# A change to a kernel

A Trainium2 kernel in Tile for eight cores. Each change is traced through the code before it is run; then its result is given, and at the end why.

## The inputs

From the reference program:

~~~python
D_MODEL = 1024
BATCH = 1
SEQ = 1024
DEPTH = 1
D_CONV = D_MODEL
CONV_K = 3
HEAD_DIM = 64
N_HEADS = 16
N_KV_HEADS = 4
GROUP = N_HEADS // N_KV_HEADS
D_ATTN = N_HEADS * HEAD_DIM
D_KV = N_KV_HEADS * HEAD_DIM
WINDOW = 128
BLOCK = 128
ROT_DIM = HEAD_DIM // 4
ROPE_THETA = 500000.0
ATTN_SCALE = 1.0 / math.sqrt(HEAD_DIM)
NEG_INF = -1e30
D_FF = ((8 * D_MODEL // 3 + 255) // 256) * 256
EPS = 1e-5
IN_WIDTHS = (D_CONV, D_CONV, D_CONV, D_ATTN, D_KV, D_KV, D_MODEL, D_MODEL)
N_IN = sum(IN_WIDTHS)
SPLIT_POINTS = tuple(int(v) for v in np.cumsum(IN_WIDTHS)[:-1])
kernel_name = "hybrid_gated_conv_swa_sink_block"
_drawn_inputs = setup_float32
def setup_float32(seed: int = 0) -> dict:
    key = jax.random.key(0)
    ks = jax.random.split(key, 13)
    f32 = jnp.float32
    def w(k, shape, fan_in):
        return jax.random.normal(k, shape, f32) * (fan_in ** -0.5)
    def gain(k, shape):
        return 1.0 + 0.05 * jax.random.normal(k, shape, f32)
    return {
        "x": jax.random.normal(ks[0], (BATCH, SEQ, D_MODEL), f32),
        "g_mix": gain(ks[1], (DEPTH, D_MODEL)),
        "w_in": w(ks[2], (DEPTH, D_MODEL, N_IN), D_MODEL),
        "conv_w": w(ks[3], (DEPTH, CONV_K, D_CONV), CONV_K),
        "attn_sinks": 0.5 * jax.random.normal(ks[4], (DEPTH, N_HEADS), f32),
        "w_conv_out": w(ks[5], (DEPTH, D_CONV, D_MODEL), D_CONV),
        "w_attn_out": w(ks[6], (DEPTH, D_ATTN, D_MODEL), D_ATTN),
        "w_o": w(ks[7], (DEPTH, D_MODEL, D_MODEL), D_MODEL),
        "g_ffn": gain(ks[8], (DEPTH, D_MODEL)),
        "w_gate_up": w(ks[9], (DEPTH, D_MODEL, 2 * D_FF), D_MODEL),
        "w_down": w(ks[10], (DEPTH, D_FF, D_MODEL), D_FF),
        "g_final": gain(ks[11], (D_MODEL,)),
    }
def setup_float32(seed=0):
    import zlib
    import numpy as np
    out = dict(_drawn_inputs(seed))
    spreads = {}
    factors = {'attn_sinks': 8.0}
    for name, (base, spread) in spreads.items():
        noise = np.random.default_rng([zlib.crc32(name.encode()), seed]).standard_normal(out[name].shape)
        drawn = base * np.exp(spread * noise) if base else spread * noise
        out[name] = __import__('jax').numpy.asarray(drawn.astype(out[name].dtype))
    for name, factor in factors.items():
        out[name] = (out[name] * factor).astype(out[name].dtype)
    return out
def setup_inputs():
    return {k: jnp.asarray(v).astype(jnp.bfloat16) for k, v in setup_float32(0).items()}
~~~

## The kernel

This version passes the check below.

~~~python
import math
import numpy as np
import ml_dtypes
from concourse import mybir, bass
from concourse.libnrt import (
    PhysicalAddress,
    get_dma_mask_from_physical,
    logical_to_physical_core_id,
)
AF = mybir.ActivationFunctionType
ALU = mybir.AluOpType
BF = mybir.dt.bfloat16
F32 = mybir.dt.float32
EPS = 1e-5
DFF = 2816
HF = DFF // 2
NT = HF // 128
def input_shard_spec():
    return {}
def _tables():
    cst0 = np.zeros((128, 384), np.float32)
    cst0[:, 256:384] = np.roll(np.eye(128), 64, axis=1)
    cst0[:, 0:128] = np.eye(128)
    for b in (0, 64):
        for i in range(8):
            cst0[b + 8 + i, 128 + b + i] = -1.0
            cst0[b + i, 128 + b + 8 + i] = 1.0
    cst1 = np.zeros((8, 128, 1288), np.float32)
    inv = 500000.0 ** (-np.arange(0, 16, 2, dtype=np.float32) / 16)
    q = np.arange(128)[:, None]
    j = np.arange(256)[None, :]
    rel = q + 128 - j
    ok = (rel >= 0) & (rel < 128)
    for c in range(8):
        g = c // 2
        pos = np.arange(384, dtype=np.float32) + (256 * g - 128)
        pos = np.maximum(pos, 0)
        ang = pos[None, :] * inv[:, None]
        cst1[c, :, 0:384] = 1.0
        for b in (0, 64):
            cst1[c, b : b + 8, 0:384] = np.cos(ang)
            cst1[c, b + 8 : b + 16, 0:384] = np.cos(ang)
            cst1[c, b : b + 8, 384:768] = np.sin(ang)
            cst1[c, b + 8 : b + 16, 384:768] = np.sin(ang)
        okA = ok & ((j >= 128) | (g > 0))
        cst1[c, :, 768:1024] = np.where(okA, 0.0, -1e30)
        cst1[c, :, 1024:1280] = np.where(ok, 0.0, -1e30)
        cst1[c, :, 1280:1288] = 1.0 if g > 0 else 0.0
    bf = ml_dtypes.bfloat16
    return cst0.astype(bf), cst1.reshape(8 * 128, 1288).astype(bf)
def kernel(tc, ins, outs):
    nc = tc.nc
    out = outs[0]
    cst0_np, cst1_np = _tables()
    cst0_d = nc.inline_tensor(cst0_np, name="cst0_tab")
    cst1_d = nc.inline_tensor(cst1_np, name="cst1_tab")
    pid = nc.sync.partition_id()
    h = pid % 2
    row0 = (pid // 2) * 256
    SYNC = mybir.DependencyInfo(mybir.DependencyClass.Sync, mybir.DependencyReason.DATA)
    loads = []
    DEPTH = 2
    def load(dst, src):
        d = nc.sync.dma_start(out=dst, in_=src)
        if len(loads) >= DEPTH:
            tc.add_manual_dep(d.ins, loads[-DEPTH].ins.name, SYNC, reason="queue depth")
        loads.append(d)
        return d
    import contextlib
    with contextlib.ExitStack() as st:
        pool = st.enter_context(tc.sbuf_pool(name="sb", bufs=1))
        rot = st.enter_context(tc.sbuf_pool(name="rot", bufs=2))
        w8p = st.enter_context(tc.sbuf_pool(name="w8p", bufs=11))
        psp = st.enter_context(tc.tile_pool(name="ps", bufs=8, space=bass.MemoryType.PSUM))
        def ps(dtype=F32):
            n = 512 if dtype == F32 else 1024
            return psp.tile([128, n], dtype, name="pst", tag="ps")
        def sb(shape, dtype=BF, name=None):
            return pool.tile(shape, dtype, name=name)
        def w8(shape):
            return w8p.tile(shape, BF, name="w8", tag="w8")
        attF = sb([128, 8, 128], name="attF")
        cyF = sb([128, 8, 128], name="cyF")
        gcF = sb([128, 8, 128], name="gcF")
        gaF = sb([128, 8, 128], name="gaF")
        xp = sb([128, 8, 128], name="xp")
        rsp = sb([128, 128], F32, name="rsp")
        rz = sb([128, 1024], name="rz")
        outF = sb([128, 8, 1024], name="outF")
        ones = sb([128, 8], name="ones")
        nc.gpsimd.memset(ones[:], 1.0)
        onesf = sb([128, 128], F32, name="onesf")
        nc.gpsimd.memset(onesf[:], 1.0)
        sq = sb([128, 8, 128], name="sq")
        zz = sq[:, 0:4, :].rearrange("p a b -> p (a b)")
        nc.vector.memset(zz, 0.0)
        za = sb([128, 1], F32, name="za")
        nc.scalar.activation(za[:], zz[:, 0:1], AF.Exp)
        pw = ps()
        for _ in range(8):
            nc.tensor.matmul(pw[:], lhsT=zz[:, 0:128], rhs=zz, start=True, stop=True)
        nhalf = sb([128, 128], F32, name="nhalf")
        nc.gpsimd.memset(nhalf[:], -0.5)
        cst0 = sb([128, 384], name="cst0")
        nc.scalar.dma_start(out=cst0[:], in_=cst0_d[:, :])
        ident = cst0[:, 0:128]
        perm = cst0[:, 128:256]
        swap = cst0[:, 256:384]
        gfin = sb([128, 1024], name="gfin")
        nc.scalar.dma_start(out=gfin[:], in_=ins["g_final"][:].partition_broadcast(128))
        vec = sb([16, 128], name="vec")
        vecc = sb([12, 128], name="vecc")
        nc.scalar.dma_start(out=vec[0:8, :], in_=ins["g_mix"][0].rearrange("(a b) -> a b", b=128))
        nc.scalar.dma_start(out=vec[8:16, :], in_=ins["g_ffn"][0].rearrange("(a b) -> a b", b=128))
        X = ins["x"][0]
        xA = sb([128, 1024], name="xA")
        xB = sb([128, 1024], name="xB")
        xH = sb([128, 1024], name="xH")
        load(xA[:], X[bass.ds(row0, 128), :])
        load(xB[:], X[bass.ds(row0 + 128, 128), :])
        for k in range(3):
            nc.sync.dma_start(
                out=vecc[4 * k : 4 + 4 * k, :],
                in_=ins["conv_w"][0][k, bass.ds(h * 512, 512)].rearrange("(a b) -> a b", b=128),
            )
        W = ins["w_in"][0].rearrange("(k p) n -> p k n", p=128)
        def seg(name, off, size, pieces):
            t = w8([128, 8, size]) if size == 512 else sb([128, 8, size], name=name)
            w = size // pieces
            def go(i):
                load(t[:, :, i * w : (i + 1) * w], W[:, :, bass.ds(h * size + (off + i * w), w)])
            return t, go
        wq, go_q = seg("wq", 3072, 512, 1)
        wk, go_k = seg("wk", 4096, 128, 1)
        wv, go_v = seg("wv", 4352, 128, 1)
        wcx, go_cx = seg("wcx", 2048, 512, 2)
        wcc, go_cc = seg("wcc", 1024, 512, 2)
        wcb, go_cb = seg("wcb", 0, 512, 2)
        wgc, go_gc = seg("wgc", 4608, 512, 2)
        wga, go_ga = seg("wga", 5632, 512, 2)
        for k0 in (0, 4):
            load(wq[:, k0 : k0 + 4, :], W[:, k0 : k0 + 4, bass.ds(h * 512 + 3072, 512)])
        load(xH[:], X[bass.ds((row0 + 896) % 1024, 128), :])
        go_k(0)
        go_v(0)
        cst1 = sb([128, 1288], name="cst1")
        load(cst1[:], cst1_d[bass.ds(pid * 128, 128), :])
        sinkb = sb([128, 8], name="sinkb")
        nc.sync.dma_start(
            out=sinkb[:], in_=ins["attn_sinks"][0, bass.ds(h * 8, 8)].partition_broadcast(128)
        )
        for i in range(2):
            go_cx(i)
            go_cc(i)
            go_cb(i)
        for i in range(2):
            go_gc(i)
        for i in range(2):
            go_ga(i)
        def mid_w(name):
            src = ins[name][0].rearrange("(k p) n -> p k n", p=128)
            res = []
            for half in range(2):
                t = w8([128, 4, 1024])
                for e in range(2):
                    k0 = half * 4 + e * 2
                    load(t[:, 2 * e : 2 * e + 2, :], src[:, k0 : k0 + 2, :])
                res.append(t)
            return lambda k, lo, n: res[k // 4][:, k % 4, lo : lo + n]
        Wc = mid_w("w_conv_out")
        Wa = mid_w("w_attn_out")
        xO = sb([128, 1024], name="xO")
        load(xO[:], X[bass.ds(pid * 128, 128), :])
        Wo = mid_w("w_o")
        GU = ins["w_gate_up"][0].rearrange("(k p) n -> p k n", p=128)
        gus = [[], []]
        for c0, w in ((0, 512), (512, 512), (1024, 384)):
            ts = [w8([128, 8, w]) for _ in range(2)]
            for lo in range(0, w, 256):
                n = min(256, w - lo)
                for e in range(2):
                    load(ts[e][:, :, lo : lo + n], GU[:, :, bass.ds(h * HF + (e * DFF + c0 + lo), n)])
            for e in range(2):
                gus[e].append(ts[e])
        Wg = lambda k, i: gus[0][i // 4][:, k, (i % 4) * 128 : (i % 4) * 128 + 128]
        Wu = lambda k, i: gus[1][i // 4][:, k, (i % 4) * 128 : (i % 4) * 128 + 128]
        wd_s = ins["w_down"][0]
        wds = []
        late = []
        for i0, n in ((0, 4), (4, 4), (8, 3)):
            t = w8([128, n, 1024])
            for e in range(0, n, 2):
                m = min(2, n - e)
                late.append(load(
                    t[:, e : e + m, :],
                    wd_s[bass.ds(h * HF + (i0 + e) * 128, m * 128), :].rearrange("(k p) n -> p k n", p=128),
                ))
            wds.append(t)
        Wd = lambda i, c: wds[i // 4][:, i % 4, c * 512 : (c + 1) * 512]
        pt = ps(BF)
        nc.tensor.transpose(pt[:, 0:16], vec[:, :], ident[0:16, 0:16])
        gv = sb([128, 16], F32, name="gv")
        nc.vector.tensor_copy(gv[:], pt[:, 0:16])
        hT = sb([128, 8, 384], name="hT")
        rstd = {}
        def rms(n, xt):
            ms = sb([128, 1], F32, name=f"ms{n}")
            junk = rot.tile([128, 1024], BF, name="junk", bufs=1)
            if n == 1:
                nc.vector.tensor_tensor_reduce(
                    out=junk[:], in0=xt[:], in1=xt[:], scale=1.0 / 1024, scalar=0.0,
                    op0=ALU.mult, op1=ALU.add, accum_out=ms[:],
                )
            else:
                nc.scalar.activation(junk[:], xt[:], AF.Square, scale=1.0 / 32, accum_out=ms[:])
            rs = sb([128, 1], F32, name=f"rs{n}")
            nc.gpsimd.tensor_scalar(ms[:], ms[:], EPS, None, op0=ALU.add)
            nc.gpsimd.tensor_tensor(rs[:], ms[:], nhalf[:, 0:1], op=ALU.pow)
            dg = sb([128, 128], name=f"dg{n}")
            nc.vector.tensor_scalar(dg[:], ident, rs[:], None, op0=ALU.mult)
            rstd[n] = dg
        def turn(n, xt, col):
            dg = rstd[n]
            for hf in range(2):
                p = ps()
                pv = p[:].rearrange("p (a b) -> p a b", b=128)
                for kk in range(4):
                    k = hf * 4 + kk
                    nc.tensor.matmul(
                        pv[:, kk, :], lhsT=xt[:, k * 128 : (k + 1) * 128], rhs=dg[:],
                        start=True, stop=True,
                    )
                if hf == 0:
                    nc.vector.tensor_tensor(
                        hT[:, 0:4, col : col + 128], pv,
                        gv[:, 0:4].unsqueeze(2).to_broadcast([128, 4, 128]), op=ALU.mult,
                    )
                else:
                    for kk in range(4):
                        nc.scalar.mul(hT[:, 4 + kk, col : col + 128], pv[:, kk, :], gv[:, 4 + kk : 5 + kk])
        rms(0, xA)
        rms(1, xB)
        turn(0, xA, 128)
        turn(1, xB, 256)
        qr = sb([128, 4, 256], name="qr")
        kr = sb([128, 384], name="kr")
        vb = sb([128, 3, 128], name="vb")
        C = cst1[:, 0:384]
        S = cst1[:, 384:768]
        def rope(dst, src, lo, n):
            p2 = ps()
            nc.tensor.matmul(p2[:, 0:n], lhsT=perm, rhs=src, start=True, stop=True)
            t2 = rot.tile([128, 384], BF, name="ropet")
            nc.vector.tensor_tensor(t2[:, 0:n], p2[:, 0:n], S[:, lo : lo + n], op=ALU.mult)
            nc.vector.tensor_tensor(dst, src, C[:, lo : lo + n], op=ALU.mult)
            nc.vector.tensor_tensor(dst, dst, t2[:, 0:n], op=ALU.add)
        qbs = []
        for j in range(4):
            p = ps()
            for k in range(8):
                nc.tensor.matmul(
                    p[:, 0:256],
                    lhsT=wq[:, k, j * 128 : (j + 1) * 128],
                    rhs=hT[:, k, 128:384], start=(k == 0), stop=(k == 7),
                )
            qb = sb([128, 256], name=f"qb{j}")
            nc.scalar.copy(qb[:], p[:, 0:256])
            qbs.append(qb)
            if j == 0:
                rms(2, xH)
            if j == 2:
                turn(2, xH, 0)
        p = ps()
        for k in range(8):
            nc.tensor.matmul(p[:, 0:384], lhsT=wk[:, k, :], rhs=hT[:, k, :], start=(k == 0), stop=(k == 7))
        kb = sb([128, 384], name="kb")
        nc.scalar.mul(kb[:], p[:, 0:384], 0.125)
        p = ps()
        for r in range(3):
            for k in range(8):
                nc.tensor.matmul(
                    p[:, r * 128 : (r + 1) * 128], lhsT=hT[:, k, r * 128 : (r + 1) * 128],
                    rhs=wv[:, k, :], start=(k == 0), stop=(k == 7),
                )
        nc.scalar.mul(vb[:].rearrange("p a b -> p (a b)"), p[:, 0:384], 0.5)
        rope(kr[:], kb[:], 0, 384)
        for j in range(4):
            rope(qr[:, j, :], qbs[j][:], 128, 256)
        pt = ps(BF)
        nc.tensor.transpose(pt[:, 0:12], vecc[:, :], ident[0:12, 0:12])
        cvw = sb([128, 12], F32, name="cvw")
        nc.vector.tensor_copy(cvw[:], pt[:, 0:12])
        ks = sb([128, 384], name="ks")
        p = ps()
        nc.tensor.matmul(p[:, 0:384], lhsT=swap, rhs=kr[:], start=True, stop=True)
        nc.scalar.copy(ks[:], p[:, 0:384])
        sinkf = sb([128, 8], F32, name="sinkf")
        nc.vector.tensor_copy(sinkf[:], sinkb[:])
        flag = sb([128, 1], F32, name="flag")
        nc.vector.tensor_copy(flag[:], cst1[:, 1280:1281])
        att = sb([128, 2, 4, 128], name="att")
        cy = sb([128, 2, 4, 128], name="cy")
        gcs = sb([128, 2, 4, 128], name="gcs")
        gas = sb([128, 2, 4, 128], name="gas")
        def attn_scores(j):
            mx = rot.tile([128, 4], F32, name="mx", bufs=4)
            res = []
            for e in range(2):
                p = ps()
                lo = 64 * e
                for b in range(2):
                    nc.tensor.matmul(
                        p[:, b * 256 : (b + 1) * 256],
                        lhsT=qr[lo : lo + 64, j, b * 128 : (b + 1) * 128],
                        rhs=(kr if e == j // 2 else ks)[lo : lo + 64, b * 128 : b * 128 + 256],
                        start=True, stop=True,
                    )
                tt = rot.tile([128, 2, 256], F32, name="tt", bufs=3)
                sk = sinkf[:, 2 * j + e : 2 * j + e + 1]
                for b in range(2):
                    nc.vector.tensor_tensor_reduce(
                        out=tt[:, b, :], in0=p[:, b * 256 : (b + 1) * 256],
                        in1=cst1[:, 768 + 256 * b : 1024 + 256 * b], scale=1.0, scalar=sk,
                        op0=ALU.add, op1=ALU.max, accum_out=mx[:, 2 * e + b : 2 * e + b + 1],
                    )
                res.append(tt)
            ngm = rot.tile([128, 4], F32, name="ngm", bufs=4)
            nc.vector.tensor_scalar(ngm[:], mx[:], -1.0, None, op0=ALU.mult)
            es = rot.tile([128, 4], F32, name="es", bufs=4)
            nc.vector.tensor_tensor(
                es[:].rearrange("p (e b) -> p e b", e=2),
                ngm[:].rearrange("p (e b) -> p e b", e=2),
                sinkf[:, 2 * j : 2 * j + 2].unsqueeze(2).to_broadcast([128, 2, 2]),
                op=ALU.add,
            )
            pr = rot.tile([128, 4, 256], BF, name="pr", bufs=4)
            sm = rot.tile([128, 4], F32, name="sm", bufs=4)
            for e in range(2):
                for b in range(2):
                    i = 2 * e + b
                    nc.scalar.activation(
                        pr[:, i, :], res[e][:, b, :], AF.Exp, bias=ngm[:, i : i + 1], scale=1.0,
                        accum_out=sm[:, i : i + 1],
                    )
            nc.scalar.activation(es[:], es[:], AF.Exp)
            nc.vector.tensor_tensor(sm[:], sm[:], es[:], op=ALU.add)
            nc.vector.reciprocal(sm[:], sm[:])
            for i in range(4):
                if i % 2:
                    nc.scalar.mul(pr[:, i, :], pr[:, i, :], sm[:, i : i + 1])
                else:
                    nc.vector.tensor_scalar(pr[:, i, :], pr[:, i, :], sm[:, i : i + 1], None, op0=ALU.mult)
            return pr
        def attn_turn(pr):
            p = ps(BF)
            for i in range(4):
                for kb_ in range(2):
                    n = 2 * i + kb_
                    nc.tensor.transpose(
                        p[:, n * 128 : (n + 1) * 128], pr[:, i, kb_ * 128 : (kb_ + 1) * 128], ident
                    )
            pT = rot.tile([128, 8, 128], BF, name="pT")
            nc.vector.tensor_copy(pT[:].rearrange("p a b -> p (a b)"), p[:])
            return pT
        def attn_out(j, pT):
            o = ps()
            for e in range(2):
                lo = 64 * e
                for b in range(2):
                    for kb_ in range(2):
                        nc.tensor.matmul(
                            o[lo : lo + 64, b * 128 : (b + 1) * 128],
                            lhsT=vb[:, b + kb_, 64 * (j // 2) : 64 * (j // 2) + 64],
                            rhs=pT[:, 4 * e + 2 * b + kb_, :],
                            start=(kb_ == 0), stop=(kb_ == 1),
                        )
            nc.scalar.copy(att[:, :, j, :], o[:, 0:256].rearrange("p (b r) -> p b r", b=2))
        def conv(t):
            cs = slice(t * 128, (t + 1) * 128)
            pcx, pcc, pcb = ps(), ps(), ps()
            for w, p, lo in ((wcx, pcx, 126), (wcc, pcc, 126), (wcb, pcb, 128)):
                for k in range(8):
                    nc.tensor.matmul(
                        p[:, 0 : 384 - lo], lhsT=w[:, k, cs], rhs=hT[:, k, lo:384],
                        start=(k == 0), stop=(k == 7),
                    )
            cxs = rot.tile([128, 258], BF, name="cxs")
            nc.scalar.copy(cxs[:], pcx[:, 0:258])
            u = rot.tile([128, 258], BF, name="u")
            nc.vector.tensor_tensor(u[:], pcc[:, 0:258], cxs[:], op=ALU.mult)
            nc.vector.tensor_scalar(u[:, 0:2], u[:, 0:2], flag[:], None, op0=ALU.mult)
            y = rot.tile([128, 256], BF, name="y")
            wc = lambda i: cvw[:, 4 * i + t : 1 + 4 * i + t]
            nc.vector.tensor_scalar(y[:], u[:, 0:256], wc(0), None, op0=ALU.mult)
            nc.vector.scalar_tensor_tensor(y[:], in0=u[:, 1:257], scalar=wc(1), in1=y[:], op0=ALU.mult, op1=ALU.add)
            nc.vector.scalar_tensor_tensor(y[:], in0=u[:, 2:258], scalar=wc(2), in1=y[:], op0=ALU.mult, op1=ALU.add)
            nc.vector.scalar_tensor_tensor(
                cy[:, :, t, :], in0=pcb[:, 0:256].rearrange("p (b r) -> p b r", b=2), scalar=0.5,
                in1=y[:].rearrange("p (b r) -> p b r", b=2), op0=ALU.mult, op1=ALU.mult,
            )
        def gates(w, dst, t):
            if True:
                p = ps()
                for e in range(2):
                    for k in range(8):
                        nc.tensor.matmul(
                            p[:, e * 256 : (e + 1) * 256], lhsT=w[:, k, (t + e) * 128 : (t + e + 1) * 128],
                            rhs=hT[:, k, 128:384], start=(k == 0), stop=(k == 7),
                        )
                nc.scalar.activation(
                    dst[:, :, t : t + 2, :], p[:].rearrange("p (t b r) -> p b t r", t=2, b=2), AF.Tanh, scale=0.5
                )
        G8 = [list(range(8))]
        shared = [attF[:], cyF[:], gcF[:], gaF[:], xp[:], rsp[:], rz[:], outF[:]]
        with tc.collective(replica_groups=G8, shared_outs=shared, sems=8) as cc:
            def arms():
                for arm in tc.SwitchCoreId([mybir.EngineType.Pool], n=128):
                    ph = int(arm) % 128
                    yield ph, ph % 2, PhysicalAddress.from_phys(ph), PhysicalAddress.from_phys(ph ^ 1)
            def spread(src, dst, sem):
                for ph, hh, me, peer in arms():
                    for b, to in ((1 - hh, peer), (hh, me)):
                        cc.remote_dma(
                            dst[:, 4 * hh : 4 * hh + 4, :].rearrange("p a b -> p (a b)"),
                            src[:, b].rearrange("p a b -> p (a b)"),
                            remote_sem=cc.sems[sem], pid=to.pnc, routing_id=to.rid, dma_engine_mask=0xFFFF,
                        )
                cc.wait_inc(cc.sems[sem], 32, acquire=[dst[:]])
            def to_peer(src, dst, sem):
                for ph, hh, me, peer in arms():
                    cc.remote_dma(
                        dst, src, remote_sem=cc.sems[sem], pid=peer.pnc, routing_id=peer.rid, dma_engine_mask=0xFFFF
                    )
                cc.wait_inc(cc.sems[sem], 16, acquire=[dst])
            S0 = attn_scores(0)
            conv(0)
            S1 = attn_scores(1)
            conv(1)
            S2 = attn_scores(2)
            conv(2)
            T0 = attn_turn(S0)
            S3 = attn_scores(3)
            conv(3)
            attn_out(0, T0)
            T1 = attn_turn(S1)
            spread(cy, cyF, 1)
            gates(wgc, gcs, 0)
            attn_out(1, T1)
            T2 = attn_turn(S2)
            gates(wgc, gcs, 2)
            spread(gcs, gcF, 2)
            attn_out(2, T2)
            T3 = attn_turn(S3)
            gates(wga, gas, 0)
            attn_out(3, T3)
            spread(att, attF, 0)
            gates(wga, gas, 2)
            spread(gas, gaF, 3)
            nc.scalar.activation(za[:], za[:], AF.Silu)
            mg = [sb([128, 4, 128], name=f"mg{b}") for b in range(2)]
            def proj(w, src):
                res = []
                for b in range(2):
                    p = ps()
                    for oo in range(4):
                        o = b * 4 + oo
                        for k in range(8):
                            nc.tensor.matmul(
                                p[:, oo * 128 : (oo + 1) * 128], lhsT=w(k, o * 128, 128),
                                rhs=src[:, k, :], start=(k == 0), stop=(k == 7),
                            )
                    res.append(p)
                return res
            pc = proj(Wc, cyF)
            m1 = []
            for b in range(2):
                m = sb([128, 512], name=f"m1{b}")
                nc.vector.scalar_tensor_tensor(
                    m[:], in0=gcF[:, 4 * b : 4 * b + 4, :].rearrange("p a b -> p (a b)"), scalar=1.0,
                    in1=pc[b][:], op0=ALU.add, op1=ALU.mult,
                )
                m1.append(m)
            pa = proj(Wa, attF)
            for b in range(2):
                m2 = rot.tile([128, 512], BF, name="m2")
                nc.vector.scalar_tensor_tensor(
                    m2[:], in0=gaF[:, 4 * b : 4 * b + 4, :].rearrange("p a b -> p (a b)"), scalar=1.0,
                    in1=pa[b][:], op0=ALU.add, op1=ALU.mult,
                )
                nc.vector.tensor_tensor(
                    mg[b][:].rearrange("p a b -> p (a b)"), m1[b][:], m2[:], op=ALU.add
                )
            px = [ps(), ps()]
            for half in range(2):
                for b in range(2):
                    for oo in range(4):
                        o = b * 4 + oo
                        reg = px[b][:, oo * 128 : (oo + 1) * 128]
                        if half == 0:
                            nc.tensor.matmul(
                                reg, lhsT=xO[:, o * 128 : (o + 1) * 128], rhs=ident, start=(oo == 0), stop=False,
                            )
                        for kk in range(4):
                            nc.tensor.matmul(
                                reg, lhsT=Wo(half * 4 + kk, o * 128, 128), rhs=mg[half][:, kk, :],
                                start=False, stop=(half == 1 and oo == 3 and kk == 3),
                            )
            xo = sb([128, 8, 128], name="xo")
            x2T = sb([128, 8, 128], name="x2T")
            for b in range(2):
                for e in range(2):
                    o = b * 4 + e * 2
                    src = px[b][:, e * 256 : (e + 1) * 256].rearrange("p (a b) -> p a b", a=2)
                    nc.vector.tensor_tensor(
                        xo[:, o : o + 2, :], src,
                        gv[:, 8 + o : 10 + o].unsqueeze(2).to_broadcast([128, 2, 128]), op=ALU.mult,
                    )
                nc.scalar.activation(
                    sq[:, b * 4 : b * 4 + 4, :].rearrange("p a b -> p (a b)"), px[b][:], AF.Square, scale=1.0 / 32
                )
            to_peer(xo[:].rearrange("p a b -> p (a b)"), xp[:].rearrange("p a b -> p (a b)"), 4)
            for b in range(2):
                nc.scalar.copy(x2T[:, b * 4 : b * 4 + 4, :].rearrange("p a b -> p (a b)"), px[b][:])
            rsB = sb([128, 256], F32, name="rsB")
            rc = sb([128, 1], F32, name="rc")
            dgo = sb([128, 128], F32, name="dgo")
            def stats():
                p = ps()
                for k in range(8):
                    nc.tensor.matmul(p[:, 0:1], lhsT=sq[:, k, :], rhs=ones[:, 0:1], start=(k == 0), stop=(k == 7))
                nc.vector.tensor_scalar(rc[:], p[:, 0:1], EPS, None, op0=ALU.add)
                nc.gpsimd.tensor_tensor(rc[:], rc[:], nhalf[:, 0:1], op=ALU.pow)
                nc.vector.tensor_scalar(dgo[:], ident, rc[:], None, op0=ALU.mult)
            def stats2():
                p = ps()
                nc.tensor.matmul(p[:, 0:128], lhsT=onesf[:], rhs=dgo[:], start=True, stop=True)
                nc.vector.tensor_copy(rsB[:, 0:128], p[:, 0:128])
                to_peer(rsB[:, 0:128], rsp[:], 5)
                nc.vector.tensor_copy(rsB[:, 128:256], rsp[:])
            aT = []
            def ffn_mm(i, p, rhs, col):
                for e, w in enumerate((Wg, Wu)):
                    for k in range(8):
                        nc.tensor.matmul(
                            p[:, e * 256 + col : e * 256 + col + 128], lhsT=w(k, i),
                            rhs=rhs[:, k, :], start=(k == 0), stop=(k == 7),
                        )
            def ffn_act(i, p):
                t = rot.tile([128, 2, 256], BF, name="fft", bufs=3)
                nc.vector.tensor_tensor(
                    t[:], p[:].rearrange("p (e r) -> p e r", e=2),
                    rsB[:].unsqueeze(1).to_broadcast([128, 2, 256]), op=ALU.mult,
                )
                s = rot.tile([128, 256], BF, name="ffs", bufs=3)
                nc.scalar.activation(s[:], t[:, 0, :], AF.Silu)
                a = sb([128, 256], name=f"aT{i}")
                nc.vector.tensor_tensor(a[:], s[:], t[:, 1, :], op=ALU.mult)
                aT.append(a)
            AHEAD = 3
            pf = []
            for i in range(AHEAD):
                p = ps()
                pf.append(p)
                ffn_mm(i, p, xo, 0)
                if i == 0:
                    stats()
                if i == 1:
                    stats2()
            for i in range(AHEAD):
                ffn_mm(i, pf[i], xp, 128)
                ffn_act(i, pf[i])
            for i in range(AHEAD, NT):
                p = ps()
                ffn_mm(i, p, xo, 0)
                ffn_mm(i, p, xp, 128)
                ffn_act(i, p)
            pz = xA
            pp = [ps(), ps()]
            for i in range(NT):
                for c in range(2):
                    nc.tensor.matmul(
                        pp[c][:], lhsT=aT[i][:, 128:256], rhs=Wd(i, c),
                        start=(i == 0), stop=(i == NT - 1),
                    )
            nc.vector.tensor_copy(pz[:, 0:512], pp[0][:])
            nc.scalar.copy(pz[:, 512:1024], pp[1][:])
            to_peer(pz[:], rz[:], 6)
            po = [ps(), ps()]
            yb = xB
            sst = sb([128, 2], F32, name="sst")
            for c in range(2):
                for i in range(NT):
                    nc.tensor.matmul(
                        po[c][:], lhsT=aT[i][:, 0:128], rhs=Wd(i, c),
                        start=(i == 0), stop=False,
                    )
                for oo in range(4):
                    nc.tensor.matmul(
                        po[c][:, oo * 128 : (oo + 1) * 128], lhsT=x2T[:, c * 4 + oo, :], rhs=ident,
                        start=False, stop=False,
                    )
                nc.tensor.matmul(po[c][:], lhsT=ident, rhs=rz[:, c * 512 : (c + 1) * 512], start=False, stop=True)
                junk = rot.tile([128, 512], BF, name="junk2", bufs=1)
                nc.scalar.activation(junk[:], po[c][:], AF.Square, scale=1.0 / 32, accum_out=sst[:, c : c + 1])
            rsf = sb([128, 1], F32, name="rsf")
            nc.vector.tensor_tensor(rsf[:], sst[:, 0:1], sst[:, 1:2], op=ALU.add)
            nc.gpsimd.tensor_scalar(rsf[:], rsf[:], EPS, None, op0=ALU.add)
            nc.gpsimd.tensor_tensor(rsf[:], rsf[:], nhalf[:, 0:1], op=ALU.pow)
            for c in range(2):
                cs = slice(c * 512, (c + 1) * 512)
                nc.vector.scalar_tensor_tensor(
                    yb[:, cs], in0=po[c][:], scalar=rsf[:], in1=gfin[:, cs], op0=ALU.mult, op1=ALU.mult
                )
            for arm in tc.SwitchCoreId([mybir.EngineType.Pool], n=256):
                lg = arm.logical
                r = lg % 8
                me = arm.pa.phys
                dst = logical_to_physical_core_id(lg - r, arm.node_id_4, trn_type="TRN2")
                mask = get_dma_mask_from_physical(me, dst)
                to = PhysicalAddress.from_phys(dst)
                cc.remote_dma(
                    outF[:, r, :], yb[:], remote_sem=cc.sems[7], pid=to.pnc, routing_id=to.rid, dma_engine_mask=mask
                )
                if r == 0:
                    tot = sum(
                        bin(get_dma_mask_from_physical(
                            logical_to_physical_core_id(lg + s, arm.node_id_4, trn_type="TRN2"), dst)).count("1")
                        for s in range(8)
                    )
                    cc.wait_inc(cc.sems[7], tot, acquire=[outF[:]])
            with tc.If(pid == 0):
                nc.sync.dma_start(out=out[0].rearrange("(r p) n -> p r n", p=128), in_=outF[:])
~~~

## The check

Each version is built for the chip and then run in the instruction-level simulator with its race detector on. The run must end, and the outputs must be finite and agree with the reference within bounds. A version can fail by a data race, a semaphore race, a deadlock, NaN or inf, wrong values, a read of memory that it has not written, or a refusal by the build. The simulator fills memory that was never written with NaN and refuses most reads of bytes that still belong to an earlier tile. Tile gives a tile its slot at its first write; tiles of one tag take their slots in the order in which the code first writes them, while other ready work may be reordered; a deadlock over slots is found when the kernel is built.

## Change 1, to the kernel above

~~~diff
--- before.py
+++ after.py
@@ -59,11 +59,12 @@
     row0 = (pid // 2) * 256
     SYNC = mybir.DependencyInfo(mybir.DependencyClass.Sync, mybir.DependencyReason.DATA)
     loads = []
-    DEPTH = 2
+    depth = [4]
     def load(dst, src):
         d = nc.sync.dma_start(out=dst, in_=src)
-        if len(loads) >= DEPTH:
-            tc.add_manual_dep(d.ins, loads[-DEPTH].ins.name, SYNC, reason="queue depth")
+        n = depth[0]
+        if len(loads) >= n:
+            tc.add_manual_dep(d.ins, loads[-n].ins.name, SYNC, reason="queue depth")
         loads.append(d)
         return d
     import contextlib
@@ -83,8 +84,8 @@
         cyF = sb([128, 8, 128], name="cyF")
         gcF = sb([128, 8, 128], name="gcF")
         gaF = sb([128, 8, 128], name="gaF")
-        xp = sb([128, 8, 128], name="xp")
-        rsp = sb([128, 128], F32, name="rsp")
+        xs = sb([128, 4, 8, 64], name="xs")
+        rsB = sb([128, 4, 64], F32, name="rsB")
         rz = sb([128, 1024], name="rz")
         outF = sb([128, 8, 1024], name="outF")
         ones = sb([128, 8], name="ones")
@@ -168,6 +169,7 @@
                 res.append(t)
             return lambda k, lo, n: res[k // 4][:, k % 4, lo : lo + n]
         Wc = mid_w("w_conv_out")
+        depth[0] = 2
         Wa = mid_w("w_attn_out")
         xO = sb([128, 1024], name="xO")
         load(xO[:], X[bass.ds(pid * 128, 128), :])
@@ -185,6 +187,7 @@
         Wg = lambda k, i: gus[0][i // 4][:, k, (i % 4) * 128 : (i % 4) * 128 + 128]
         Wu = lambda k, i: gus[1][i // 4][:, k, (i % 4) * 128 : (i % 4) * 128 + 128]
         wd_s = ins["w_down"][0]
+        depth[0] = 4
         wds = []
         late = []
         for i0, n in ((0, 4), (4, 4), (8, 3)):
@@ -411,8 +414,8 @@
                     dst[:, :, t : t + 2, :], p[:].rearrange("p (t b r) -> p b t r", t=2, b=2), AF.Tanh, scale=0.5
                 )
         G8 = [list(range(8))]
-        shared = [attF[:], cyF[:], gcF[:], gaF[:], xp[:], rsp[:], rz[:], outF[:]]
-        with tc.collective(replica_groups=G8, shared_outs=shared, sems=8) as cc:
+        shared = [attF[:], cyF[:], gcF[:], gaF[:], xs[:], rsB[:], rz[:], outF[:]]
+        with tc.collective(replica_groups=G8, shared_outs=shared, sems=10) as cc:
             def arms():
                 for arm in tc.SwitchCoreId([mybir.EngineType.Pool], n=128):
                     ph = int(arm) % 128
@@ -426,12 +429,14 @@
                             remote_sem=cc.sems[sem], pid=to.pnc, routing_id=to.rid, dma_engine_mask=0xFFFF,
                         )
                 cc.wait_inc(cc.sems[sem], 32, acquire=[dst[:]])
-            def to_peer(src, dst, sem):
+            def to_peer(pairs, sem):
                 for ph, hh, me, peer in arms():
-                    cc.remote_dma(
-                        dst, src, remote_sem=cc.sems[sem], pid=peer.pnc, routing_id=peer.rid, dma_engine_mask=0xFFFF
-                    )
-                cc.wait_inc(cc.sems[sem], 16, acquire=[dst])
+                    for src, dst in pairs:
+                        cc.remote_dma(
+                            dst, src, remote_sem=cc.sems[sem], pid=peer.pnc, routing_id=peer.rid,
+                            dma_engine_mask=0xFFFF,
+                        )
+                cc.wait_inc(cc.sems[sem], 16 * len(pairs), acquire=[dst for _, dst in pairs])
             S0 = attn_scores(0)
             conv(0)
             S1 = attn_scores(1)
@@ -505,23 +510,22 @@
                                 reg, lhsT=Wo(half * 4 + kk, o * 128, 128), rhs=mg[half][:, kk, :],
                                 start=False, stop=(half == 1 and oo == 3 and kk == 3),
                             )
-            xo = sb([128, 8, 128], name="xo")
             x2T = sb([128, 8, 128], name="x2T")
             for b in range(2):
                 for e in range(2):
                     o = b * 4 + e * 2
-                    src = px[b][:, e * 256 : (e + 1) * 256].rearrange("p (a b) -> p a b", a=2)
+                    src = px[b][:, e * 256 : (e + 1) * 256].rearrange("p (a s r) -> p s a r", a=2, s=2)
                     nc.vector.tensor_tensor(
-                        xo[:, o : o + 2, :], src,
-                        gv[:, 8 + o : 10 + o].unsqueeze(2).to_broadcast([128, 2, 128]), op=ALU.mult,
+                        xs[:, 0:4:3, o : o + 2, :], src,
+                        gv[:, 8 + o : 10 + o].unsqueeze(1).unsqueeze(3).to_broadcast([128, 2, 2, 64]), op=ALU.mult,
                     )
                 nc.scalar.activation(
                     sq[:, b * 4 : b * 4 + 4, :].rearrange("p a b -> p (a b)"), px[b][:], AF.Square, scale=1.0 / 32
                 )
-            to_peer(xo[:].rearrange("p a b -> p (a b)"), xp[:].rearrange("p a b -> p (a b)"), 4)
+            xv = xs[:].rearrange("p s a r -> p s (a r)")
+            to_peer([(xv[:, 0], xv[:, 1]), (xv[:, 3], xv[:, 2])], 4)
             for b in range(2):
                 nc.scalar.copy(x2T[:, b * 4 : b * 4 + 4, :].rearrange("p a b -> p (a b)"), px[b][:])
-            rsB = sb([128, 256], F32, name="rsB")
             rc = sb([128, 1], F32, name="rc")
             dgo = sb([128, 128], F32, name="dgo")
             def stats():
@@ -534,99 +538,149 @@
             def stats2():
                 p = ps()
                 nc.tensor.matmul(p[:, 0:128], lhsT=onesf[:], rhs=dgo[:], start=True, stop=True)
-                nc.vector.tensor_copy(rsB[:, 0:128], p[:, 0:128])
-                to_peer(rsB[:, 0:128], rsp[:], 5)
-                nc.vector.tensor_copy(rsB[:, 128:256], rsp[:])
-            aT = []
-            def ffn_mm(i, p, rhs, col):
+                nc.vector.tensor_copy(rsB[:, 0:4:3, :], p[:, 0:128].rearrange("p (s r) -> p s r", s=2))
+                to_peer([(rsB[:, 0], rsB[:, 1]), (rsB[:, 3], rsB[:, 2])], 5)
+            aT = [sb([128, NT, 128], name=f"aT{P}") for P in range(2)]
+            def gu(i, dst, rhs):
                 for e, w in enumerate((Wg, Wu)):
                     for k in range(8):
-                        nc.tensor.matmul(
-                            p[:, e * 256 + col : e * 256 + col + 128], lhsT=w(k, i),
-                            rhs=rhs[:, k, :], start=(k == 0), stop=(k == 7),
-                        )
-            def ffn_act(i, p):
-                t = rot.tile([128, 2, 256], BF, name="fft", bufs=3)
+                        nc.tensor.matmul(dst(e), lhsT=w(k, i), rhs=rhs(k), start=(k == 0), stop=(k == 7))
+            def ffn_act(t, s_in, dsts):
+                sl = rot.tile([128, 256], BF, name="ffs", bufs=3)
+                sv = sl[:].rearrange("p (a r) -> p a r", a=2)
+                nc.scalar.activation(sv, t(0), AF.Silu)
+                for n, d in enumerate(dsts):
+                    nc.vector.tensor_tensor(d, sv[:, n, :], t(1)[:, n, :], op=ALU.mult)
+            def wide(i):
+                p = ps()
+                v = p[:].rearrange("p (e s r) -> p e s r", e=2, s=4)
+                gu(i, lambda e: v[:, e, 0:4:3, :], lambda k: xs[:, 0:4:3, k, :])
+                return v
+            def wide2(i, v):
+                gu(i, lambda e: v[:, e, 1:3, :], lambda k: xs[:, 1:3, k, :])
+                t = rot.tile([128, 2, 2, 128], BF, name="fft", bufs=3)
                 nc.vector.tensor_tensor(
-                    t[:], p[:].rearrange("p (e r) -> p e r", e=2),
-                    rsB[:].unsqueeze(1).to_broadcast([128, 2, 256]), op=ALU.mult,
-                )
-                s = rot.tile([128, 256], BF, name="ffs", bufs=3)
-                nc.scalar.activation(s[:], t[:, 0, :], AF.Silu)
-                a = sb([128, 256], name=f"aT{i}")
-                nc.vector.tensor_tensor(a[:], s[:], t[:, 1, :], op=ALU.mult)
-                aT.append(a)
+                    t[:].rearrange("p e a r -> p e (a r)"), v.rearrange("p e s r -> p e (s r)"),
+                    rsB[:].rearrange("p s r -> p (s r)").unsqueeze(1).to_broadcast([128, 2, 256]), op=ALU.mult,
+                )
+                ffn_act(lambda e: t[:, e], 2, [aT[0][:, i, :], aT[1][:, i, :]])
+            def narrow(P, i):
+                p = ps()
+                v = p[:].rearrange("p (a e r) -> p a e r", a=2, e=2)
+                for n in range(2):
+                    gu(
+                        i + n, lambda e: v[:, n, e, :].rearrange("p (s r) -> p s r", s=2),
+                        lambda k: xs[:, 2 * P : 2 * P + 2, k, :],
+                    )
+                t = rot.tile([128, 2, 2, 128], BF, name="fft", bufs=3)
+                nc.vector.tensor_tensor(
+                    t[:].rearrange("p a e r -> p (a e) r"), p[:].rearrange("p (a r) -> p a r", a=4),
+                    rsB[:, 2 * P : 2 * P + 2, :].rearrange("p s r -> p (s r)").unsqueeze(1).to_broadcast([128, 4, 128]),
+                    op=ALU.mult,
+                )
+                sl = rot.tile([128, 2, 128], BF, name="ffs", bufs=3)
+                nc.scalar.activation(sl[:], t[:, :, 0, :], AF.Silu)
+                nc.vector.tensor_tensor(aT[P][:, i : i + 2, :], sl[:], t[:, :, 1, :], op=ALU.mult)
             AHEAD = 3
             pf = []
             for i in range(AHEAD):
-                p = ps()
-                pf.append(p)
-                ffn_mm(i, p, xo, 0)
+                pf.append(wide(i))
                 if i == 0:
                     stats()
                 if i == 1:
                     stats2()
             for i in range(AHEAD):
-                ffn_mm(i, pf[i], xp, 128)
-                ffn_act(i, pf[i])
-            for i in range(AHEAD, NT):
-                p = ps()
-                ffn_mm(i, p, xo, 0)
-                ffn_mm(i, p, xp, 128)
-                ffn_act(i, p)
+                wide2(i, pf[i])
             pz = xA
-            pp = [ps(), ps()]
-            for i in range(NT):
+            yb = xB
+            own = (slice(0, 64), slice(64, 128))
+            CS = (slice(0, 512), slice(512, 1024))
+            def residual(P, po, c):
+                for oo in range(4):
+                    nc.tensor.matmul(
+                        po[c][own[P], oo * 128 : (oo + 1) * 128],
+                        lhsT=x2T[:, c * 4 + oo, 64 * P : 64 * P + 64], rhs=ident,
+                        start=False, stop=False,
+                    )
+            def send_z(P, po, c):
+                src = po[c][own[1 - P], :]
+                dst = pz[own[1 - P], CS[c]]
+                if c == 0:
+                    nc.vector.tensor_copy(dst, src)
+                else:
+                    nc.scalar.copy(dst, src)
+                to_peer([(dst, rz[own[1 - P], CS[c]])], 6 + c)
+            def down(P, by_col):
+                po = [ps(), ps()]
+                def mm(i, c):
+                    if i < NT - 1:
+                        nc.tensor.matmul(po[c][:], lhsT=aT[P][:, i, :], rhs=Wd(i, c), start=(i == 0), stop=False)
+                        return
+                    for r in (own[1 - P], own[P]):
+                        nc.tensor.matmul(
+                            po[c][r, :], lhsT=aT[P][:, i, r], rhs=Wd(i, c), start=False, stop=(r == own[1 - P])
+                        )
+                    residual(P, po, c)
+                if by_col:
+                    for c in range(2):
+                        for i in range(NT):
+                            mm(i, c)
+                        send_z(P, po, c)
+                else:
+                    for i in range(NT):
+                        for c in range(2):
+                            mm(i, c)
+                    for c in range(2):
+                        send_z(P, po, c)
+                return po
+            def final(P, po):
+                r = own[P]
+                sst = sb([128, 2], F32, name=f"sst{P}")
+                rsf = sb([128, 1], F32, name=f"rsf{P}")
                 for c in range(2):
                     nc.tensor.matmul(
-                        pp[c][:], lhsT=aT[i][:, 128:256], rhs=Wd(i, c),
-                        start=(i == 0), stop=(i == NT - 1),
-                    )
-            nc.vector.tensor_copy(pz[:, 0:512], pp[0][:])
-            nc.scalar.copy(pz[:, 512:1024], pp[1][:])
-            to_peer(pz[:], rz[:], 6)
-            po = [ps(), ps()]
-            yb = xB
-            sst = sb([128, 2], F32, name="sst")
-            for c in range(2):
-                for i in range(NT):
-                    nc.tensor.matmul(
-                        po[c][:], lhsT=aT[i][:, 0:128], rhs=Wd(i, c),
-                        start=(i == 0), stop=False,
-                    )
-                for oo in range(4):
-                    nc.tensor.matmul(
-                        po[c][:, oo * 128 : (oo + 1) * 128], lhsT=x2T[:, c * 4 + oo, :], rhs=ident,
-                        start=False, stop=False,
-                    )
-                nc.tensor.matmul(po[c][:], lhsT=ident, rhs=rz[:, c * 512 : (c + 1) * 512], start=False, stop=True)
-                junk = rot.tile([128, 512], BF, name="junk2", bufs=1)
-                nc.scalar.activation(junk[:], po[c][:], AF.Square, scale=1.0 / 32, accum_out=sst[:, c : c + 1])
-            rsf = sb([128, 1], F32, name="rsf")
-            nc.vector.tensor_tensor(rsf[:], sst[:, 0:1], sst[:, 1:2], op=ALU.add)
-            nc.gpsimd.tensor_scalar(rsf[:], rsf[:], EPS, None, op0=ALU.add)
-            nc.gpsimd.tensor_tensor(rsf[:], rsf[:], nhalf[:, 0:1], op=ALU.pow)
-            for c in range(2):
-                cs = slice(c * 512, (c + 1) * 512)
-                nc.vector.scalar_tensor_tensor(
-                    yb[:, cs], in0=po[c][:], scalar=rsf[:], in1=gfin[:, cs], op0=ALU.mult, op1=ALU.mult
-                )
-            for arm in tc.SwitchCoreId([mybir.EngineType.Pool], n=256):
-                lg = arm.logical
-                r = lg % 8
-                me = arm.pa.phys
-                dst = logical_to_physical_core_id(lg - r, arm.node_id_4, trn_type="TRN2")
-                mask = get_dma_mask_from_physical(me, dst)
-                to = PhysicalAddress.from_phys(dst)
-                cc.remote_dma(
-                    outF[:, r, :], yb[:], remote_sem=cc.sems[7], pid=to.pnc, routing_id=to.rid, dma_engine_mask=mask
-                )
-                if r == 0:
-                    tot = sum(
-                        bin(get_dma_mask_from_physical(
-                            logical_to_physical_core_id(lg + s, arm.node_id_4, trn_type="TRN2"), dst)).count("1")
-                        for s in range(8)
-                    )
-                    cc.wait_inc(cc.sems[7], tot, acquire=[outF[:]])
-            with tc.If(pid == 0):
-                nc.sync.dma_start(out=out[0].rearrange("(r p) n -> p r n", p=128), in_=outF[:])
+                        po[c][r, :], lhsT=ident[own[1 - P], own[1 - P]], rhs=rz[own[1 - P], CS[c]],
+                        start=False, stop=True,
+                    )
+                    junk = rot.tile([128, 512], BF, name="junk2", bufs=1)
+                    nc.scalar.activation(junk[r, :], po[c][r, :], AF.Square, scale=1.0 / 32, accum_out=sst[r, c : c + 1])
+                nc.vector.tensor_tensor(rsf[r], sst[r, 0:1], sst[r, 1:2], op=ALU.add)
+                nc.gpsimd.tensor_scalar(rsf[r], rsf[r], EPS, None, op0=ALU.add)
+                nc.gpsimd.tensor_tensor(rsf[r], rsf[r], nhalf[r, 0:1], op=ALU.pow)
+                for c in range(2):
+                    nc.vector.scalar_tensor_tensor(
+                        yb[r, CS[c]], in0=po[c][r, :], scalar=rsf[r], in1=gfin[r, CS[c]],
+                        op0=ALU.mult, op1=ALU.mult,
+                    )
+                for arm in tc.SwitchCoreId([mybir.EngineType.Pool], n=256):
+                    lg = arm.logical
+                    k = lg % 8
+                    me = arm.pa.phys
+                    dst = logical_to_physical_core_id(lg - k, arm.node_id_4, trn_type="TRN2")
+                    mask = get_dma_mask_from_physical(me, dst)
+                    to = PhysicalAddress.from_phys(dst)
+                    cc.remote_dma(
+                        outF[r, k, :], yb[r, :], remote_sem=cc.sems[8 + P], pid=to.pnc, routing_id=to.rid,
+                        dma_engine_mask=mask,
+                    )
+                    if k == 0:
+                        tot = sum(
+                            bin(get_dma_mask_from_physical(
+                                logical_to_physical_core_id(lg + s, arm.node_id_4, trn_type="TRN2"), dst)).count("1")
+                            for s in range(8)
+                        )
+                        cc.wait_inc(cc.sems[8 + P], tot, acquire=[outF[r]])
+                with tc.If(pid == 0):
+                    nc.sync.dma_start(
+                        out=out[0].rearrange("(k s p) n -> s p k n", s=2, p=64)[P], in_=outF[r]
+                    )
+            for i in range(AHEAD, NT, 2):
+                narrow(0, i)
+            po0 = down(0, False)
+            narrow(1, AHEAD)
+            narrow(1, AHEAD + 2)
+            final(0, po0)
+            for i in range(AHEAD + 4, NT, 2):
+                narrow(1, i)
+            po1 = down(1, True)
+            final(1, po1)
~~~

### Trace

1. The diff, in order.
- `load`: `DEPTH = 2` becomes `depth[0]`, which is 4, then 2 after `Wc`, then 4 before `wds`.
- `xp`, `xo` become `xs[128,4,8,64]`. `rsp` and the local `rsB` become a shared `rsB[128,4,64]` F32.
- `sems` goes from 8 to 10. `to_peer` takes pairs and waits for `16 * len(pairs)`.
- The FFN input goes to slots 0 and 3 of `xs`; the peer's halves land in slots 1 and 2.
- The FFN is split into `wide`/`wide2` (i = 0..2) and `narrow(P, i)` (two i per bank). `aT` becomes two `[128,11,128]` tiles.
- `down`, `send_z`, `residual` and `final` run per half P, with semaphores 6+c and 8+P, half-partition `rz`/`pz`/`yb`/`outF`, and two output DMAs.

2. Load depth. Each dependency points at `loads[-n]`, an earlier load on the same sync queue, so no edge points forward. The tag `w8` has 21 tiles over 11 slots: six input tiles, Wc 2, Wa 2, Wo 2, gate/up 6, down 3. The last tile needs the slot of tile 9, the second Wa tile, whose readers need no later load. No cycle arises.

3. Space. `xo` + `xp` were 2048 + 2048 bytes per partition, and `xs` is 4·8·64·2 = 4096. `aT` was 11·512 = 5632 and is now 2·11·256 = 5632. `rsp` (512) is gone. The growth is one extra `sst`/`rsf` pair, so the total falls.

4. Slot meaning. `"p (a s r) -> p s a r"` with s=2 puts own rows 0–63 in slot 0 and own rows 64–127 in slot 3, since `0:4:3` selects {0, 3}. The pairs `(xv[:, 0], xv[:, 1]), (xv[:, 3], xv[:, 2])` give slot 1 = peer rows 0–63 and slot 2 = peer rows 64–127. Half 0 (slots 0, 1) has own rows at columns 0–63; half 1 (slots 2, 3) has own rows at 64–127. This agrees with `own = (slice(0, 64), slice(64, 128))`.
The multiply has three free dims [2,2,64] per operand. The Trainium skill describes `s3s3d3_tt` as three 3-D patterns and says that partitions are carried by a separate channel count, so three free dims fit. The `gv` broadcast has steps 0, 1, 0, which is correct.

5. Could the peer's write of slots 1, 2 meet a local access? The local write and `wide` reads touch elements 0–511 and 1536–2047; remote writes touch 512–1535. `wide2` and `narrow` read slots 1 and 2 after `acquire=[dst for _, dst in pairs]`, with a wait of 32 from two 16-increment transfers. `rsB` has the same shape: local 0 and 3, remote 1 and 2, 256 bytes each. The bytes are disjoint, though each strided span encloses the remote slots; only a detector working on bounding spans would object. No printed line shows which is used.

6. FFN banks. `wide` writes `v[:, e, 0:4:3, :]`, `wide2` writes `v[:, e, 1:3, :]`. Each eight-matmul group closes before the next `start`, which clears bits and not data, so finished columns survive. `narrow` runs i = 3, 5, 7, 9 and writes i, i+1, ending at 10 = NT-1. For P=1 it is 3, 5, then 7, 9. With `wide2` for 0..2, every `aT[P][:, i, :]` is written before `down(P)`. Both `fft` forms are 1024 bytes and both `ffs` forms 512. `ffn_act` is called with three arguments, matching its definition; `s_in` is unused.

7. `down` flags. i=0 has `start=True` over all 128 partitions and 512 columns; i=1..9 add. i=10 is split into two M=64 matmuls over column halves, `start=False`, so they add. `residual` adds into `own[P]`: out[m,n] = x2T[n, 64P+m], the right residual row. `stop` closes `own[1 - P]`, whose two quadrants are then read. The remaining `own[P]` group closes in `final`. Zero regions are per bank and quadrant by the Trainium skill, so the halves are independent.

8. Is `send_z` safe beside later PE writes? It reads `po[c][own[1 - P], :]`, and `final` writes `po[c][own[P], :]`, different quadrants. Tile also orders same-bank accesses of two engines within the tile.

9. `final` identity. For P=0, `ident[64:128, 64:128]` and `rz[64:128, ...]` give K=64 from row 64, into output partitions 0–63. The peer sent its `pz[64:128]`, which holds this core's rows 0–63. For P=1 the halves swap. Both operands start on the same partition. Could a row-tile clash occur in one bank? Each bank gets one such matmul, held until `rz` is acquired; the c=0 and c=1 matmuls share one row tile and go to different banks.

10. Semaphores 6 and 7 are each used in both halves. Could the peer's half-1 increment meet this core's half-0 wait? Per core the Pool order is: send 6, wait 6, send 7, wait 7, then half 1 the same way. `wait_inc` belongs to Pool code, as it also sits inside a Pool-only arm in `final`. The peer's second send on 6 follows its first wait on 7, which needs this core's first send on 7, which follows this core's first wait on 6. The second send on 7 follows the peer's second wait on 6, which needs this core's second send on 6, issued after its first wait on 7. So both reuses are handshaked, given that blocks keep their program order on Pool. Semaphores 8 and 9 have one use each, and 0–9 fit `sems=10`.

11. Deadlock. Each send precedes its wait on both cores, and neither send needs the other's receipt within the same step. `final(0)` on cores 1–7 sends without waiting for core 0, apart from core 1, whose `rz` was sent before. PSUM tiles from `po0` on: 2 + 2 narrow, 2 narrow, then `po1` 2, eight in all, with `po0` freed by `final(0)` without needing a later tile. No circular slot wait appears.

12. Output halves. In `final`, `yb`, `gfin`, `rsf`, `sst`, `nhalf` and `po` use partition range r. `sst[r]` is written by ACT's accumulator before its add. `outF[r, k, :]` is disjoint across k and P. `tot` counts the mask bits of all eight senders, as before; 64 partitions divide over 16 engines. The view `"(k s p) n -> s p k n"` [P] is [64,8,1024], row 128k+64P+p, matching partition 64P+p. The core 0 read of `outF[0:64]` is disjoint from half-1 arrivals in 64–127.

13. `pz = xA` and `yb = xB` were last read by `turn`, long before. The two halves write disjoint partitions, so the half-0 remote read of `yb[0:64]` is not overwritten by half 1.

14. Weighing. No certain fault was found. The riskiest new access is the second use of semaphores 6 and 7, closed by `to_peer([(dst, rz[own[1 - P], CS[c]])], 6 + c)`, whose alternation makes each reuse follow the partner's earlier wait. What remains possible is a semaphore complaint if Pool waits were moved, or a complaint about the interleaved slots of `xs`. The forecast is a pass.

Verdict before the run: it passes the check (chance of passing: 75 in 100).

### Result

The version failed with a semaphore race.

~~~text
concourse.bass_interp.WorkerRaceCondition: Worker process crashed during simulation: 7 (exit code 1), 8 (exit code 1)
Worker 7 raised bass_rust.SemaphoreRace: core 7 (I-3693) increments semaphore 107:collective_6_88 from 16 to 32 and is ordered neither after PE (I-5390)'s wait for it >= 16 nor after core 7 (I-2957) (incremented it to 16), which that wait counted: on hardware it may land first and be what that wait saw instead.
(The other workers' errors are in this exception's `raised`, and on stderr.)
~~~

## Trying a fix

The message says that core 7's I-3693 takes collective_6 from 16 to 32 and is ordered neither after PE's I-5390, which waits for 16, nor after I-2957, which supplied that 16. `send_z` passes `6 + c` for both halves, so slot 6 gains 16 in `down(0, False)` and 16 in `down(1, True)`; slot 7 does likewise. The PE wait is likely that of `final(0, po0)`'s `rz` matmul. Step 10's handshake does not exist: `cc.wait_inc` by default holds no engine, and half 1's send needs nothing from half 0's receipt. DMAs may finish out of order, so the second increment can satisfy the first wait. Each half needs its own pair of semaphores. That mends slot 7 too and adds no wait to Pool; slots 0 to 5, 8 and 9 serve one exchange each.

~~~diff
--- before.py
+++ after.py
@@ -416,5 +416,5 @@
         G8 = [list(range(8))]
         shared = [attF[:], cyF[:], gcF[:], gaF[:], xs[:], rsB[:], rz[:], outF[:]]
-        with tc.collective(replica_groups=G8, shared_outs=shared, sems=10) as cc:
+        with tc.collective(replica_groups=G8, shared_outs=shared, sems=12) as cc:
             def arms():
                 for arm in tc.SwitchCoreId([mybir.EngineType.Pool], n=128):
@@ -610,5 +610,5 @@
                 else:
                     nc.scalar.copy(dst, src)
-                to_peer([(dst, rz[own[1 - P], CS[c]])], 6 + c)
+                to_peer([(dst, rz[own[1 - P], CS[c]])], 6 + c + 4 * P)
             def down(P, by_col):
                 po = [ps(), ps()]
~~~

Half 0 uses slots 6 and 7, half 1 uses 10 and 11, and each gains exactly 16 once, so no later increment can stand in for a counted one. `final` keeps 8 and 9, and `sems=12` covers 0 to 11. No tile or byte count changes. The remaining risk is a fault that the stop hid, in the K=64 `rz` matmuls, the half-partition output transfers or the values; the trace found none there. Chance of passing: 84 in 100.

The patched version passed the check.

The pass confirms that separate `rz` slots per half end the reported race and that no further fault stops the check; the version was not run on a chip. The patch cures the fault: it gives up no overlap, keeps every part of the change, and no other slot needs mending. "half 1's send needs nothing from half 0's receipt" is too wide: on Pool the sender's `final(0)` is written before that send and needs the sender's own receipt, not the receiver's. "Each half needs its own pair of semaphores" is too strict: an order from the receiver's wait, or from the first increments, to the second push would also do.

## Why change 1 failed

A wait for at least a count is safe from an increment that it did not count if that increment is ordered after the wait or after the increments that it counted. Here neither order exists. Before the change, `to_peer(pz[:], rz[:], 6)` ran once, so semaphore 6 had no second increment to order.

The Trainium skill's DMA page warns of in-flight transfers sharing one semaphore. In written order, though, 128 `narrow(1, …)` matmuls and 16 of `down(1)` for c = 0 separate the pushes. On a chip, no printed line or run shows a stale read, and likely only the checker objects.

The trace in hindsight. Step 10 asked the right question and closed it wrongly. It put waits in the Pool order ("send 6, wait 6, send 7, wait 7") because `wait_inc` appears inside a Pool arm. Being placed in that arm does not make it an executed Pool wait: the calls carry no `block_collective=True`. The reader of `rz` is `nc.tensor.matmul` in `final`, on PE. Tracing what the second push depends on, through `dst`, `po`, `aT[P]`, would have found no edge from the receiver's PE wait. The patched version needs no such edge.

Step 14 repeats the claim that the alternation closes the reuse, and its remark about Pool waits being moved supposes waits that do not exist.

Step 11 is sound: `yb` depends on `rz` on every core, but `rz` comes only from the peer `ph ^ 1`, so among cores 1–7 only core 1 depends on core 0, through a push that core 0 sends before its own `final(0)`. Its conclusion of no deadlock holds, since the half-0 `rz` pushes do not need those reads.

To carry over. When a change makes a `to_peer` semaphore serve two transfers with a wait for each, find the engine that reads the acquired buffer and look for a dependency from that read, or from the increments that its wait counted, back to the peer's second send. A plain `cc.wait_inc` supplies none on Pool.
